# A change to a kernel

A Trainium2 kernel in raw Bass. Each change is traced through the code before it is run; then its result is given, and at the end why.

## The inputs

From the reference program:

~~~python
D_MODEL = 1024
BATCH = 1
SEQ = 2048
DEPTH = 1
EPS = 1e-6
GLA_HEADS = 4
GLA_DK = 48
GLA_DV = 96
GLA_QK_WIDTH = GLA_HEADS * GLA_DK
GLA_WIDTH = GLA_HEADS * GLA_DV
GLA_RANK = 16
GLA_GATE_NORM = 16.0
GLA_CHUNK = 64
FOX_HEADS = 6
FOX_DH = 64
FOX_WIDTH = FOX_HEADS * FOX_DH
FOX_BLOCK = 128
MEM_LEN = 256
MEM_HEADS = 4
MEM_DH = 64
MEM_WIDTH = MEM_HEADS * MEM_DH
MIX_WIDTH = GLA_WIDTH + FOX_WIDTH + MEM_WIDTH
IN_SPLITS = (GLA_QK_WIDTH, GLA_QK_WIDTH, GLA_WIDTH, GLA_RANK, GLA_WIDTH,
             FOX_WIDTH, FOX_WIDTH, FOX_WIDTH, FOX_HEADS, FOX_WIDTH,
             MEM_WIDTH, MEM_WIDTH)
IN_COLS = sum(IN_SPLITS)
kernel_name = "hymba_gla_fox_memory_block"
_drawn_inputs = setup_inputs
def setup_inputs(seed: int = 0) -> dict:
    key = jax.random.key(seed)
    ks = jax.random.split(key, 14)
    f32 = jnp.float32
    nrm = lambda k, s: jax.random.normal(k, s, f32)
    return {
        "x": nrm(ks[0], (BATCH, SEQ, D_MODEL)),
        "mem": nrm(ks[1], (BATCH, MEM_LEN, D_MODEL)),
        "norm_g": 1.0 + 0.02 * nrm(ks[2], (DEPTH, D_MODEL)),
        "w_in": nrm(ks[3], (DEPTH, D_MODEL, IN_COLS)) * D_MODEL ** -0.5,
        "w_alpha_up": nrm(ks[4], (DEPTH, GLA_RANK, GLA_QK_WIDTH)) * GLA_RANK ** -0.5,
        "b_alpha": 0.1 * nrm(ks[5], (DEPTH, GLA_QK_WIDTH)),
        "b_forget": 2.0 + 0.5 * nrm(ks[6], (DEPTH, FOX_HEADS)),
        "gla_norm_g": 1.0 + 0.02 * nrm(ks[7], (DEPTH, GLA_DV)),
        "mem_norm_g": 1.0 + 0.02 * nrm(ks[8], (DEPTH, D_MODEL)),
        "w_mem_kv": nrm(ks[9], (DEPTH, D_MODEL, 2 * MEM_WIDTH)) * D_MODEL ** -0.5,
        "w_out": nrm(ks[10], (DEPTH, MIX_WIDTH, D_MODEL)) * MIX_WIDTH ** -0.5,
        "final_norm_g": 1.0 + 0.02 * nrm(ks[11], (D_MODEL,)),
    }
def setup_inputs(seed=0):
    import zlib
    import numpy as np
    out = dict(_drawn_inputs(seed))
    spreads = {}
    factors = {'norm_g': 3.728,
     'b_alpha': 3.483,
     'gla_norm_g': 8.0,
     'mem_norm_g': 8.0,
     'final_norm_g': 2.829}
    for name, (base, spread) in spreads.items():
        noise = np.random.default_rng([zlib.crc32(name.encode()), seed]).standard_normal(out[name].shape)
        drawn = base * np.exp(spread * noise) if base else spread * noise
        out[name] = __import__('jax').numpy.asarray(drawn.astype(out[name].dtype))
    for name, factor in factors.items():
        out[name] = (out[name] * factor).astype(out[name].dtype)
    return out
~~~

## The kernel

This version passes the check below. Parts that the changes do not touch are left out, as marked.

~~~python
import concourse.bass as bass
from concourse import mybir
from contextlib import ExitStack
F32 = mybir.dt.float32
F32R = mybir.dt.float32r
BF16 = mybir.dt.bfloat16
ALU = mybir.AluOpType
ACT = mybir.ActivationFunctionType
AX = mybir.AxisListType
P = 128
D = 1024
T = 2048
M = 256
# ... lines 14 to 16 left out
CH = 512
NCH = T // CH
# ... lines 19 to 24 left out
NSPLIT, NGATE, NRAW = 8, 8, 6
# ... lines 26 to 90 left out
def memory_keys_values(nc, scr, consts, tokens, mem, mem_norm_g, w_mem_kv):
# ... lines 92 to 97 left out
    with ctx:
# ... lines 99 to 116 left out
        with nc.Block() as block:
# ... lines 118 to 202 left out
            def _(pe):
# ... lines 204 to 212 left out
                for i in range(MT):
                    for kk in range(KT):
                        pe.wait_ge(w_lo, kk // QK + 1)
                        for n, (a, b) in enumerate(PASSES):
# ... lines 217 to 219 left out
                for t in range(MT):
                    if t:
                        tokens.spread(pe, 0)
                    for kk in range(KT):
                        for n, (a, b) in enumerate(PASSES):
# ... lines 225 to 228 left out
class TokenStage:
# ... lines 230 to 329 left out
    def low_part(self, dve, hT, t):
        for n, ks in enumerate(self.parts(t)):
# ... lines 332 to 335 left out
def project_tokens(nc, scr, tk, hT, fglr, w_cols):
# ... lines 337 to 339 left out
    with ctx:
# ... lines 341 to 349 left out
        with nc.Block() as block:
# ... lines 351 to 431 left out
            def _(pe):
                for t in range(TT):
# ... lines 434 to 437 left out
                    for kk in range(KT):
# ... lines 439 to 442 left out
                        for n, (a, b) in enumerate(PASSES):
# ... lines 444 to 448 left out
                for kk in range(KT):
                    for n, (a, b) in enumerate(PASSES):
# ... lines 451 to 478 left out
def columns_and_linear_attention(nc, scr, ident, gla_mask, opening, tk, hT, fglr, w_cols, b_forget, w_alpha_up, b_alpha,
                                 gla_norm_g):
    CU = ColumnUnits
# ... lines 482 to 484 left out
    KR = HB + GLA_DK
    W2 = 2 * GLA_DV
    GV = GLA_H * GLA_DV
    RING = 4
    PAIRS = 2
# ... lines 490 to 494 left out
    QT, MB = CH // P, M // P
# ... lines 496 to 498 left out
    with ctx:
# ... lines 500 to 523 left out
        with gla_ctx:
# ... lines 525 to 533 left out
            S = [[kg.sb(f"S{r}{p}", [KR, W2]) for p in range(PAIRS)] for r in range(RING)]
            on, mx = kg.sb("on", [P, GV]), [kg.sb(f"mx{s}", [P, 3, P]) for s in range(2)]
# ... lines 536 to 540 left out
        prob = [k.sb(f"prob{s}", [P, QT, M]) for s in range(2)]
# ... lines 542 to 544 left out
        mx2 = k.sb("mx2", [P, QT])
        nm, rsum, rinv = ([k.sb(f"{n}{s}", [P, QT]) for s in range(2)] for n in ("nm", "rsum", "rinv"))
# ... lines 547 to 578 left out
        with nc.Block() as block:
            @block.sync
            def _(sp):
# ... lines 582 to 602 left out
                def load_gate(n):
                    if n >= 2:
                        sp.wait_ge(mixed, n - 1)
                    if n % NCH == 0:
                        last = NCH * (NRAW + 2) + n // NCH
                        sp.wait_ge(stored[last % 2], CU.sent_before(last + 2))
# ... lines 609 to 754 left out
            def _(pe):
# ... lines 756 to 785 left out
                def outputs(n):
# ... lines 787 to 789 left out
                    for p in range(PAIRS):
                        o = ops[:, p * W2:(p + 1) * W2]
                        for e in range(2):
# ... lines 793 to 795 left out
                            nc.tensor.matmul(o[GLA_C * e:GLA_C * (e + 1), :],
                                             qd[n % 2][:, p, GLA_C * e:GLA_C * (e + 1)], S[m % RING][p][:, :],
# ... lines 798 to 824 left out
                def memory_scores(t):
# ... lines 826 to 828 left out
                    else:
                        pe.wait_ge(m_expd, QT * t)
# ... lines 831 to 833 left out
                    for i in range(QT):
# ... lines 835 to 839 left out
                def memory_transposes(t):
                    for j in range(MB):
                        if t:
                            pe.wait_ge(m_pt_lo, MB * (t - 1) + j + 1)
                        for i in range(QT):
                            if j == 0:
                                pe.wait_ge(m_normed, QT * t + i + 1)
# ... lines 847 to 865 left out
                for u in range(CU.UNITS):
# ... lines 867 to 897 left out
                    for kk in range(KT):
                        for r, (a_, b_) in enumerate(PASSES):
# ... lines 900 to 904 left out
            def _(act):
# ... lines 906 to 969 left out
                def memory_exponentials(t):
# ... lines 971 to 974 left out
                    for i in range(QT):
# ... lines 976 to 1014 left out
            def _(dve):
# ... lines 1016 to 1072 left out
                def advance_states(n):
# ... lines 1074 to 1077 left out
                    for e in range(2):
                        m = 2 * n + e
                        for p in range(PAIRS):
                            if m:
                                dve.wait_ge(state_done, 2 * PAIRS * (m - 1) + 2 * p + 2)
                            for h in range(2):
                                rows = slice(HB * h, HB * h + GLA_DK)
                                cols = slice(h * GLA_DV, (h + 1) * GLA_DV)
                                nc.vector.scalar_tensor_tensor(
                                    S[(m + 1) % RING][p][rows, cols], S[m % RING][p][rows, cols],
# ... lines 1088 to 1090 left out
                def gated(n):
# ... lines 1092 to 1125 left out
                def memory_maxima(t, n):
                    dve.wait_ge(m_scored, 2 * t + n + 1)
                    tiles = slice(2 * n, 2 * n + 2)
                    nc.vector.tensor_reduce(mx2[:, tiles], sps[n][:, :].rearrange("p (i c) -> p i c", c=M), AX.X, ALU.max
                                            ).then_inc(m_reduced, 1)
                    dve.wait_ge(m_reduced, 2 * t + n + 1)
                    nc.vector.tensor_scalar(nm[t % 2][:, tiles], mx2[:, tiles], -MSCALE, None, ALU.mult
                                            ).then_inc(m_maxed, 1)
                def memory_invert(t):
                    dve.wait_ge(m_expd, QT * (t + 1))
                    if t >= 2:
                        dve.wait_ge(m_normed, QT * (t - 1))
# ... lines 1138 to 1149 left out
                for u in range(CU.UNITS):
# ... lines 1151 to 1157 left out
                    if n is not None:
# ... lines 1159 to 1165 left out
                        else:
                            if 0 <= n < NS:
                                advance_states(n)
                            if n >= 1:
                                gated(n - 1)
# ... lines 1171 to 1175 left out
                    now, ahead = CU.turn_at(u, 0), CU.turn_at(u, -2)
                    for n in range(2):
                        if now is not None:
                            memory_low_part(now, n)
                        if ahead is not None:
                            memory_maxima(ahead, n)
                    if ahead is not None:
                        memory_invert(ahead)
                    evacuate(u)
            @block.gpsimd
            def _(pool):
# ... lines 1187 to 1223 left out
                def clear_tiles():
# ... lines 1225 to 1229 left out
                    for r in range(RING):
                        for p in range(PAIRS):
                            pool.memset(S[r][p][:, :], 0.0).then_inc(cleared, 1)
# ... lines 1233 to 1259 left out
                def fill_opening():
                    pool.wait_ge(w_lo, NCOL)
                    pool.wait_ge(m_normed, QT * (CU.turn_at(CU.UNITS - 7, -2) + 1))
# ... lines 1263 to 1275 left out
                def memory_norm(t):
                    pool.wait_ge(m_inverted, t + 1)
                    for i in range(QT):
# ... lines 1279 to 1320 left out
class Ring:
    def __init__(self, it, per):
        self.it, self.per = it, per
    def at(self, n):
        return self.it * self.per + n
# ... lines 1326 to 1339 left out
class Head:
    def __init__(self, nc, ctx, scr, e, opening=None):
# ... lines 1342 to 1345 left out
        self.tiles = {n: k.sb(n, [P, T - CH * self.n0], F32R) for n in ("qa", "qb", "ka", "kb")}
# ... lines 1347 to 1351 left out
    def cols(self, name, c0, n=1):
        if c0 < self.n0:
            return self.opening.part(name)
        return self.tiles[name][:, (c0 - self.n0) * CH:(c0 - self.n0 + n) * CH]
# ... lines 1356 to 1362 left out
        zeroed, filled, before = self.zeroed, self.filled, c0 - self.n0
# ... lines 1364 to 1399 left out
def forgetting_attention(nc, scr, ident, ident_b, mask, opening, first, weights_out):
# ... lines 1401 to 1403 left out
    QT = CH // P
# ... lines 1405 to 1416 left out
    with ctx:
# ... lines 1418 to 1420 left out
        prob = [k.sb(f"prob{b}", [P, QT, T]) for b in range(2)]
# ... lines 1422 to 1436 left out
        names = ("pool_goes gate_scaled gate_loaded0 gate_loaded1 scored negated folded maxed expd transposed pt_hi pt_lo "
                 "weighed inverted ones_made rinv_hi rinv_lo diag_done spread low_done added scaled gated sp_goes").split()
        (pool_goes, gate_scaled, gate_loaded0, gate_loaded1, scored, negated, folded, maxed, expd, transposed, pt_hi, pt_lo,
         weighed, inverted, ones_made, rinv_hi, rinv_lo, diag_done, spread, low_done, added, scaled, gated,
         sp_goes) = map(k.sem, names)
        gate_loaded, stored = (gate_loaded0, gate_loaded1), weights_out.heads_stored
        n_scores = sum(len(list(score_units(*t))) for t in turns)
        n_keys = sum(len(list(key_units(*t))) for t in turns)
        n_turns = len(turns)
        def folds_before(t):
            return sum(QT * max(g - 1, 0) for _, g in turns[:t])
        def at_turn(t):
            return (sum(len(list(score_units(*x))) for x in turns[:t]),
                    sum(len(list(key_units(*x))) for x in turns[:t]))
        def plan(t, last):
            units = list(key_units(*turns[t]))
            ahead = [] if last and t + 1 == n_turns else list(score_units(*turns[(t + 1) % n_turns]))
            done, tiles, out = 0, 0, []
            for m in range(len(units)):
                upto = min(len(ahead), -(-len(ahead) * (m + 1) * 4 // (3 * len(units))))
                ready = (done if m + 1 < len(units) else upto) * QT // len(ahead) if ahead else 0
                out.append((units[m], list(range(done, upto)), list(range(tiles, ready))))
                done, tiles = upto, ready
            return ahead, out
# ... lines 1461 to 1466 left out
        with nc.Block() as block:
            @block.sync
            def _(sp):
# ... lines 1470 to 1494 left out
                def round_(r, last):
                    for t, (e, g) in enumerate(turns):
                        if last and t == NG + 2:
                            for b in range(2):
                                sp.wait_ge(stored[b], 16 * (r * (n_turns // 2) + (NG + 2 - b) // 2))
# ... lines 1500 to 1503 left out
                        sp.wait_ge(gated, r * n_turns + t + 1)
                        sp.sem_inc(sp_goes, 1)
# ... lines 1506 to 1508 left out
                        if t + 2 < n_turns:
                            load_gate(r, t + 2)
                        elif not last:
                            load_gate(r + 1, t + 2 - n_turns)
                        if not last and t + 2 in (n_turns // 2, n_turns):
                            sp.wait_ge(scored, r * n_scores + at_turn(t + 2)[0])
                            sp.sem_inc(sp_goes, 1)
# ... lines 1516 to 1520 left out
                        if not last and t + 1 in (n_turns // 2, n_turns):
# ... lines 1522 to 1528 left out
            def _(pe):
                def round_(r, last, prologue=False):
                    S, K, G, E = Ring(r, n_scores), Ring(r, n_keys), Ring(r, n_turns), Ring(r, QT * n_turns)
                    def scores(u, n):
                        e, g, i, c, w = u
                        if i == QT - 1 and c == 0 and e == 0:
                            pe.wait_ge(first.loaded[g], (r + 1 + n // n_scores) * 16 * (Opening.LOADS - (g == 1)))
                        if n == n_scores // 2:
                            pe.wait_ge(second.loaded[0], (r + 1) * 16 * Opening.LOADS)
                        if n >= 2:
                            pe.wait_ge(negated, S.at(n - 1))
# ... lines 1540 to 1549 left out
                    def transposes(u, n, t, q0):
                        e, g, j, i0 = u
                        pe.wait_ge(pt_lo, K.at(n - 2 if n >= 3 else 0))
                        for i in reversed(range(i0, QT)):
                            if q0:
                                pe.wait_ge(expd, E.at(QT * t + QT - i))
# ... lines 1556 to 1559 left out
                    def weigh(u, n, t, first, last):
# ... lines 1561 to 1563 left out
                        if first:
                            pe.wait_ge(added, G.at(max(t - 1, 0)))
                        for i in (HI, LO):
                            if i == HI:
                                pe.wait_ge(pt_hi, K.at(n + 1))
                            else:
                                pe.wait_ge(pt_lo, K.at(n + 1))
                            mm = nc.tensor.matmul(ops[t % 2][:, i0 * P:CH], heads[e].value(j), pT[n % PT][i][:, i0 * P:CH],
                                                  start=(first and i == HI), stop=(last and i == LO),
                                                  skip_group_check=True)
                        mm.then_inc(weighed, 1)
                    def spread_sums(t):
                        pe.wait_ge(diag_done, G.at(t + 1))
                        pe.wait_ge(scaled, G.at(t))
# ... lines 1578 to 1581 left out
                    if prologue:
                        for n, u in enumerate(score_units(*turns[0])):
# ... lines 1584 to 1586 left out
                    for t in range(n_turns):
                        k0, s1 = at_turn(t)[1], at_turn(t + 1)[0]
                        ahead, steps = plan(t, last)
                        for m, (u, made, _) in enumerate(steps):
                            transposes(u, k0 + m, t, m == 0)
                            for a in made:
                                scores(ahead[a], s1 + a)
# ... lines 1594 to 1600 left out
                    spread_sums(n_turns - 1)
# ... lines 1602 to 1604 left out
            def _(act):
                def round_(r, last, prologue=False):
                    K, G, E = Ring(r, n_keys), Ring(r, n_turns), Ring(r, QT * n_turns)
                    def exponentials(t, i):
                        w = keys_of(turns[t % n_turns][1]) - (CH - P * (i + 1))
                        act.wait_ge(maxed, E.at(QT * t + QT - i))
# ... lines 1611 to 1613 left out
                    def pt_high(u, n):
                        e, g, j, i0 = u
                        act.wait_ge(transposed, K.at(n + 1))
                        act.wait_ge(weighed, K.at(max(n - PT + 1, 0)))
                        nc.scalar.activation(pT[n % PT][HI][:, i0 * P:CH], tps[n % 3][:, i0 * P:CH], ACT.Copy
                                             ).then_inc(pt_hi, 1)
                    def low_half(t):
                        act.wait_ge(weighed, K.at(at_turn(t + 1)[1]))
                        act.wait_ge(added, G.at(t))
                        nc.scalar.activation(low[t % 2], ops[t % 2][DH * (1 - t % 2):DH * (2 - t % 2), :], ACT.Copy
                                             ).then_inc(low_done, 1)
                        act.wait_ge(spread, G.at(t + 1))
                        act.wait_ge(gated, G.at(max(t - 1, 0)))
                        nc.scalar.activation(scale[t % 2], rps[DH * (t % 2):DH * (t % 2 + 1), :], ACT.Copy).then_inc(scaled, 1)
                    if prologue:
                        for i in reversed(range(QT)):
                            exponentials(0, i)
                        return
                    for t in range(n_turns):
                        k0 = at_turn(t)[1]
                        for m, (u, _, tiles) in enumerate(plan(t, last)[1]):
                            pt_high(u, k0 + m)
                            for i in tiles:
                                exponentials(t + 1, QT - 1 - i)
                            if ends(t, m):
                                low_half(t - 1)
                    low_half(n_turns - 1)
                first.load_high(act, 0, 1, 1)
                act.wait_ge(first.filled, 2)
                first.load_sums(act, 0, 1, 1)
                round_(0, False, prologue=True)
                for s in range(2):
                    act.wait_ge(opening.stored[s], ColumnUnits.sent_before(ColumnUnits.UNITS + s))
                act.wait_ge(opening.memory_stored, 8 * ColumnUnits.TURNS)
                rounds(act, round_)
            @block.vector
            def _(dve):
                def round_(r, last, prologue=False):
                    S, K, G, E = Ring(r, n_scores), Ring(r, n_keys), Ring(r, n_turns), Ring(r, QT * n_turns)
                    def negate(u, n, t):
                        e, g, i, c, w = u
                        dve.wait_ge(scored, S.at(n + 1))
                        if t >= 1 and i == QT - 1 and c == 0:
                            dve.wait_ge(transposed, K.at(at_turn(t - 1)[1]))
                        nc.vector.tensor_scalar(prob[t % 2][:, i, c * CH:c * CH + w], sps[n % 2][:, 0:w], -SCALE, None,
                                                ALU.mult, ALU.min, accum_out=nmax[t % 2][:, i, c:c + 1]
                                                ).then_inc(negated, 1)
                    def pt_low(u, n):
                        e, g, j, i0 = u
                        dve.wait_ge(pt_hi, K.at(n + 1))
                        nc.vector.tensor_tensor(pT[n % PT][LO][:, i0 * P:CH], tps[n % 3][:, i0 * P:CH],
                                                pT[n % PT][HI][:, i0 * P:CH].bitcast(F32), ALU.subtract
                                                ).then_inc(pt_lo, 1)
                    def invert(t):
                        dve.wait_ge(expd, E.at(QT * (t + 1)))
                        dve.wait_ge(rinv_lo, G.at(max(t - 1, 0)))
                        nc.vector.reciprocal(rinv[t % 2][:, :], rsum[t % 2][:, :]).then_inc(inverted, 1)
                    def add(t):
                        dve.wait_ge(low_done, G.at(t + 1))
                        dve.wait_ge(gated, G.at(max(t - 1, 0)))
                        nc.vector.tensor_tensor(o[t % 2], ops[t % 2][DH * (t % 2):DH * (t % 2 + 1), :], low[t % 2], ALU.add
                                                ).then_inc(added, 1)
                    if prologue:
                        for n, u in enumerate(score_units(*turns[0])):
                            negate(u, n, 0)
                        return
                    for t in range(n_turns):
                        k0, s1 = at_turn(t)[1], at_turn(t + 1)[0]
                        ahead, steps = plan(t, last)
                        for m, (u, made, _) in enumerate(steps):
                            for a in made:
                                negate(ahead[a], s1 + a, t + 1)
                            pt_low(u, k0 + m)
                            if m == 0:
                                invert(t)
                            if ends(t, m):
                                add(t - 1)
                    add(n_turns - 1)
                round_(0, False, prologue=True)
                rounds(dve, round_)
            @block.gpsimd
            def _(pool):
                for g in range(1, NCH):
                    first.fill(pool, g, 1)
                second.fill(pool, 0, NCH)
                pool.wait_ge(first.filled, 2 * (NCH - 1))
                pool.wait_ge(second.filled, 2)
# ... lines 1701 to 1707 stand in the diff
                        if 0 < g and c == 0:
                            return
                        best, this = nmax[t % 2][:, i, max(c - 1, 0):max(c - 1, 0) + 1], nmax[t % 2][:, i, c:c + 1]
                        to = nm[t % 2][:, i:i + 1] if c == g else this
                        pool.wait_ge(negated, S.at(n + 1))
                        if c > 1:
                            pool.wait_ge(folded, F.at(folds_before(t) + (QT - 1 - i) * (g - 1) + c - 1))
                        pool.sem_inc(pool_goes, 1)
                        nc.gpsimd.tensor_scalar(to, this, best, None, ALU.min).then_inc(maxed if c == g else folded, 1)
                    def diagonals(t):
                        parts, sums = rparts[t % 2], rinv[t % 2]
                        pool.wait_ge(inverted, G.at(t + 1))
                        pool.wait_ge(spread, G.at(max(t - 1, 0)))
                        pool.wait_ge(gated, G.at(max(t - 1, 0)))
                        pool.sem_inc(pool_goes, 1)
                        nc.gpsimd.tensor_copy(parts[HI][:, :], sums[:, :]).then_inc(rinv_hi, 1)
                        pool.wait_ge(rinv_hi, G.at(t + 1))
                        pool.sem_inc(pool_goes, 1)
                        nc.gpsimd.tensor_tensor(parts[LO][:, :], sums[:, :], parts[HI][:, :].bitcast(F32), ALU.subtract
                                                ).then_inc(rinv_lo, 1)
                        pool.wait_ge(rinv_lo, G.at(t + 1))
                        pool.sem_inc(pool_goes, 1)
                        for i in (HI, LO):
                            mm = nc.gpsimd.tensor_tensor(
                                diag[t % 2][i][:, :, :], ident[:, :].unsqueeze(1).to_broadcast([P, QT, P]),
                                parts[i][:, :].bitcast(F32).unsqueeze(2).to_broadcast([P, QT, P]), ALU.mult)
# ... lines 1734 to 1745 stand in the diff
                        pool.sem_inc(pool_goes, 1)
                        nc.gpsimd.tensor_tensor(om[b], o[b], gate[b], ALU.mult).then_inc(gated, 1)
# ... lines 1748 to 1760 stand in the diff
    return 8 * ROUNDS * n_turns
class OutWeights:
    OWN = 3
    ORDER = [4 * g + a for g in reversed(range(NCH)) for a in range(TT // NCH)]
    def __init__(self, nc, ctx, scr, w_out, final_norm_g):
        self.nc, self.scr, self.w_out, self.final_norm_g = nc, scr, w_out, final_norm_g
        k = Pools(nc, ctx, "outw")
        self.g = k.sb("g", [P, D])
        self.raw = [k.sb(f"raw{s}", [P, D]) for s in range(self.OWN)]
        self.mix_raw = [k.sb(f"mix{s}", [P, MIX_T, P]) for s in range(2)]
        self.loaded, self.g_loaded = [k.sem(f"loaded{kk}") for kk in range(MIX_T)], k.sem("g_loaded")
        self.mix_loaded = [k.sem(f"mix_loaded{s}") for s in range(2)]
        self.heads_stored = [k.sem(f"heads_stored{s}") for s in range(2)]
    def use(self, head):
        self.raw += [self.nc.alloc_sbuf_tensor_at(f"outw_raw{kk}", [P, D], F32, offset=head.base + 4 * D * (kk - self.OWN))
                     for kk in range(self.OWN, MIX_T)]
    def load(self, sp, kk):
        sp.dma_start(self.raw[kk][:, :], self.w_out[0, kk * P:(kk + 1) * P, :]).then_inc(self.loaded[kk], 16)
    def load_mix(self, sp, n):
        sp.dma_start(self.mix_raw[n % 2][:, :, :], self.scr.mix[self.ORDER[n]]).then_inc(self.mix_loaded[n % 2], 16)
    def first_loads(self, sp):
        for kk in range(self.OWN):
            self.load(sp, kk)
        sp.dma_start(self.g[:, :], self.final_norm_g.rearrange("(a d) -> a d", a=1)[0].partition_broadcast(P)
                     ).then_inc(self.g_loaded, 16)
def project_out(nc, out, x, weights, head_stores):
    x_t = x[0].rearrange("(t p) d -> t p d", p=P)
    out_t = out[0].rearrange("(t p) d -> t p d", p=P)
    NC = D // CH
    ORDER, w_raw, mix_raw, g = weights.ORDER, weights.raw, weights.mix_raw, weights.g
    LAST = TT - 1
    ctx = ExitStack()
    with ctx:
        k = Pools(nc, ctx, "out")
        w = [k.sb(f"w{i}", [P, MIX_T, D], F32R) for i in (HI, LO)]
        mix = [[k.sb(f"mix{s}{i}", [P, MIX_T, P], F32R) for i in (HI, LO)] for s in range(2)]
        xin, y, o = ([k.sb(f"{n}{s}", [P, D]) for s in range(2)] for n in ("x", "y", "o"))
        junk = k.sb("junk", [P, D])
        st = k.sb("st", [P, 5])
        yps = [k.ps(f"yps{s}", [P, NC, CH]) for s in range(2)]
        names = ("w_hi w_lo mix_hi mix_lo x_loaded0 x_loaded1 projected added "
                 "squared summed mean_done filled rstd_done normed stored0 stored1").split()
        (w_hi, w_lo, mix_hi, mix_lo, x_loaded0, x_loaded1, projected, added,
         squared, summed, mean_done, filled, rstd_done, normed, stored0, stored1) = map(k.sem, names)
        w_loaded, mix_loaded = weights.loaded, weights.mix_loaded
        x_loaded, stored = (x_loaded0, x_loaded1), (stored0, stored1)
        def parts(n):
            return [slice(CH * c, CH * (c + 1)) for c in range(NC)] if n == LAST else [slice(0, D)]
        with nc.Block() as block:
            @block.sync
            def _(sp):
                def load_x(n):
                    sp.dma_start(xin[n % 2][:, :], x_t[ORDER[n]]).then_inc(x_loaded[n % 2], 16)
                load_x(0)
                load_x(1)
                for s in range(2):
                    sp.wait_ge(weights.heads_stored[s], head_stores)
                for n in range(2, TT):
                    sp.wait_ge(mix_lo, n - 1)
                    weights.load_mix(sp, n)
                    sp.wait_ge(added, n - 1)
                    load_x(n)
            @block.tensor
            def _(pe):
                for t in range(TT):
                    if t >= 2:
                        pe.wait_ge(added, t - 1)
                    if t:
                        pe.wait_ge(mix_lo, t + 1)
                    columns = [range(NC)] if t < LAST else [[c] for c in range(NC)]
                    for group in columns:
                        for kk in range(MIX_T):
                            for n, (a, b) in enumerate(PASSES):
                                if t == 0:
                                    pe.wait_ge(w_lo if b == LO else w_hi, kk + 1)
                                    if kk == 0:
                                        pe.wait_ge(mix_lo if a == LO else mix_hi, 1)
                                for c in group:
                                    mm = nc.tensor.matmul(yps[t % 2][:, c, :], mix[t % 2][a][:, kk, :],
                                                          w[b][:, kk, c * CH:(c + 1) * CH],
                                                          start=(kk == 0 and n == 0), stop=(kk == MIX_T - 1 and n == 2))
                        mm.then_inc(projected, 1)
            @block.vector
            def _(dve):
# ... lines 1845 to 1856 left out
                for n in range(TT):
                    s = n % 2
                    dve.wait_ge(x_loaded[s], 16 * (n // 2 + 1))
                    for i, cols in enumerate(parts(n)):
# ... lines 1861 to 1896 left out
            def _(act):
# ... lines 1898 to 1900 left out
                for n in range(TT):
                    s = n % 2
                    for i, cols in enumerate(parts(n)):
# ... lines 1904 to 1906 left out
                    for i, cols in enumerate(parts(n)):
# ... lines 1908 to 1966 left out
~~~

## The check

Each version is built for the chip and then run in the instruction-level simulator with its race detector on. The run must end, and the outputs must be finite and agree with the reference within bounds. A version can fail by a data race, a semaphore race, a deadlock, NaN or inf, wrong values, a read of memory that it has not written, or a refusal by the build. The simulator fills memory that was never written with NaN and refuses most reads of bytes that still belong to an earlier tile.

## Change 1, to the kernel above

~~~diff
--- before.py
+++ after.py
@@ -1701,7 +1701,7 @@
                 pool.memset(ones[:, :].bitcast(F32), 1.0).then_inc(ones_made, 1)
                 pool.wait_ge(ones_made, 1)
                 def round_(r, last, prologue=False):
-                    S, G = Ring(r, n_scores), Ring(r, n_turns)
+                    S, G, E = Ring(r, n_scores), Ring(r, n_turns), Ring(r, QT * n_turns)
                     F = Ring(r, folds_before(n_turns))
                     def least(u, n, t):
                         e, g, i, c, w = u
@@ -1734,12 +1734,14 @@
                         mm.then_inc(diag_done, 1)
                         pool.wait_ge(diag_done, G.at(t + 1))
                         pool.sem_inc(pool_goes, 1)
-                    def gated_output(t):
+                    def gate_scale(t):
                         b = t % 2
                         pool.wait_ge(gate_loaded[b], 16 * (r * (n_turns // 2) + t // 2 + 1))
                         pool.wait_ge(scaled, G.at(t + 1))
                         nc.gpsimd.tensor_tensor(gate[b], scale[b], gate[b], ALU.mult
                                                 ).then_inc(gate_scaled, 1)
+                    def gated_output(t):
+                        b = t % 2
                         pool.wait_ge(gate_scaled, G.at(t + 1))
                         pool.wait_ge(added, G.at(t + 1))
                         pool.wait_ge(stored[b], 16 * (r * (n_turns // 2) + t // 2))
@@ -1748,13 +1750,32 @@
                     if prologue:
                         for n, u in enumerate(score_units(*turns[0])):
                             least(u, n, 0)
+                        pool.wait_ge(maxed, QT)
                         return
                     for t in range(n_turns):
-                        diagonals(t)
-                        for a, u in enumerate(plan(t, last)[0]):
-                            least(u, at_turn(t + 1)[0] + a, t + 1)
-                        if t:
-                            gated_output(t - 1)
+                        ahead = plan(t, last)[0]
+                        tiles = len(ahead) // QT
+                        for q in range(QT):
+                            for a in range(q * tiles, (q + 1) * tiles):
+                                least(ahead[a], at_turn(t + 1)[0] + a, t + 1)
+                            if ahead:
+                                pool.wait_ge(maxed, E.at(QT * (t + 1) + q + 1))
+                                pool.sem_inc(pool_goes, 1)
+                            if q == 0 and t >= 2:
+                                gate_scale(t - 2)
+                                pool.wait_ge(gate_scaled, G.at(t - 1))
+                                pool.sem_inc(pool_goes, 1)
+                            if q == 1 and t >= 2:
+                                gated_output(t - 2)
+                                pool.wait_ge(gated, G.at(t - 1))
+                                pool.sem_inc(pool_goes, 1)
+                            if q == 2:
+                                diagonals(t)
+                    pool.wait_ge(maxed, E.at(QT * (n_turns + (not last))))
+                    pool.sem_inc(pool_goes, 1)
+                    gate_scale(n_turns - 2)
+                    gated_output(n_turns - 2)
+                    gate_scale(n_turns - 1)
                     gated_output(n_turns - 1)
                 round_(0, False, prologue=True)
                 rounds(pool, round_)
~~~

### Trace

1. The diff, hunk by hunk.
- Hunk 1: adds `E = Ring(r, QT * n_turns)` to the Pool `round_`; used for `maxed` thresholds.
- Hunk 2: splits `gated_output` into `gate_scale` (waits `gate_loaded`, `scaled`; writes `gate[b]`; increments `gate_scaled`) and `gated_output` (waits `gate_scaled`, `added`, `stored`; writes `om[b]`; increments `gated`).
- Hunk 3: adds a prologue wait `maxed >= QT`; splits the `least` calls into QT = 4 groups, each followed by a `maxed` wait; moves `diagonals(t)` from the head of turn t to after group q = 2; moves gating from turn t-1 to turn t-2 (q = 0, q = 1); adds a tail that gates two turns. No buffer or shape changes.

2. Do the new `maxed` counts hold? `least` increments `maxed` only `if c == g`, once per tile i. With `i == QT - 1 and c == 0` as the first unit and `(QT - 1 - i) * (g - 1)` in the fold count, units run tile by tile, g+1 per tile. So `tiles = len(ahead) // QT` = g+1 and each group q ends in one `maxed` increment. The prologue gives 4. Turn 0, q = 0: wait 4·1+1 = 5; q = 3: 8. Tail, not last: `E.at(QT * (n_turns + 1))` is the value of t = n_turns-1, q = 3; in the last round `ahead` is empty and the wait is QT·n_turns. `score_units` is left out; on the printed order, Pool meets these waits with its own increments.

3. What does each Pool step in turn t need from other engines?
- `least(ahead[a])`: `negated >= S.at(n + 1)`, from DVE in turn t.
- `gate_scale(t-2)`: `scaled >= t-1`, from ACT `low_half(t-2)`, run in ACT turn t-1, needing `spread >= t-1`.
- `gated_output(t-2)`: `added >= t-1`, from DVE `add(t-2)` in DVE turn t-1.
- `diagonals(t)`: `inverted >= t+1`, `spread >= t-1`, `gated >= t-1`. The last is now produced at q = 1 of the same turn, ahead of q = 2, so that wait is met.

4. Who waits on `gated`, which now arrives one turn later? DVE `add(t-1)` in turn t: `dve.wait_ge(gated, G.at(max(t - 2, 0)))`, which needs `gated_output(t-3)`, run in Pool turn t-1, q = 1. ACT `low_half(t-1)` has the same threshold. Pool reaches turn t-1, q = 1 after the negates of DVE turn t-1, which precede. No cycle here. For `invert(t)`: `rinv_lo >= t-1` needs `diagonals(t-2)`, long before.

5. Who waits on `diag_done`? PE `spread_sums(t)`: `diag_done >= t+1`. The call inside the loop stands in left-out lines 1594 to 1600; the tail `spread_sums(n_turns - 1)` and ACT's `if ends(t, m): low_half(t - 1)` point to `spread_sums(t-1)` in PE turn t. It needs `diagonals(t-1)`, at Pool turn t-1, q = 2, which needs three groups of scores from PE turn t-1, `inverted >= t` from DVE turn t-1 at m = 0, and the gating of t-3. All precede PE turn t. `scaled >= t-1` comes from ACT turn t-1. The tail `spread_sums(n_turns-1)` needs Pool's last turn, q = 2, fed by PE's last turn. Closed by that order.

6. Does gating inside the q loop block the `maxed` stream that ACT needs? Turn t, q = 0: `gate_scale(t-2)` needs ACT's `low_half(t-2)` of turn t-1. Of Pool's increments, ACT in turn t-1 waits only for `maxed` of Pool turn t-1 and `gated >= t-3`; it also waits for `spread(t-2)` (PE turn t-1). ACT finishes turn t-1 without Pool turn t. `gated_output(t-2)` needs DVE turn t-1 and `stored[b] >= 16·((t-2)//2)`, the store of turn t-4, which SP issues after `gated >= t-3`. These producers all lie earlier.

7. Does the SP chain close a cycle? SP at turn τ waits `gated >= τ+1`, then `load_gate(τ+2)`. `gate_scale(t-2)` needs gate t-2, loaded at SP turn t-4 after `gated_output(t-4)` in Pool turn t-2: met. The head reloads follow. At τ+2 = n_turns, SP waits `gated >= n_turns-1`, that is `gated_output(n_turns-2)`, and then `scored >= r * n_scores + at_turn(n_turns)[0]`, followed by left-out lines 1516 to 1520.

8. Where does `gated_output(n_turns-2)` now run? In the tail, after all `least` calls of turn n_turns-1 and `pool.wait_ge(maxed, E.at(QT * (n_turns + 1)))`. Before the change it ran at the end of turn n_turns-1, also after that turn's `least` calls. Those calls need scores of next round's turn 0, whose first unit waits `first.loaded[g] >= (r + 1 + n // n_scores) * ...`, the reload of head `first`. At τ+2 = n_turns//2, `scored` reaches the end of the first half's scores, so head `first` (first half) reloads there; at τ+2 = n_turns head `second` reloads, needed at `n == n_scores // 2` of round r+1. The half-way case: SP turn h-2 (h = n_turns//2) needs `gated_output(h-2)`, now at Pool turn h, q = 1; SP turn h-1 needs Pool turn h+1. The reloaded `first` is needed in PE turn n_turns-1; with `NG + 2` a valid turn and h about NCH = 4, that is turn 7, after 4 and 5. The end case now runs in the tail, after that turn's `least` calls as before; `gated_output(n_turns-1)` is unmoved. No cycle on the printed waits.

9. Are buffer reuses still ordered?
- `scale[b]`: read by `gate_scale(t)`, rewritten by `low_half(t+2)` after `gated >= t+1`; `gated_output(t)` waits `gate_scaled >= t+1`. Ordered.
- `o[b]`: `add(t+2)` waits `gated >= t+1`.
- `gate[b]`: reloaded after SP's `gated` wait; `om[b]` keeps its `stored` wait.
- `diag`, `rparts`: `spread >= t-1` is kept; `rinv` is kept by `rinv_lo`.
- `nmax[(t+1)%2]`, `nm[(t+1)%2]`: DVE `negate` for turn t+1 overwrites `nmax` read by Pool for turn t-1; it waits `transposed >= at_turn(t)[1]`-type counts, behind `expd`, behind `maxed`. Pool's `nm` write follows `negated`, the same chain. Neither depended on `diagonals` coming first.

10. Same-engine neighbours. The Trainium skill, GPSIMD Engine Reference, states that consecutive Pool instructions are no barrier between cores. In the tail, `gated_output(n-2)` writes `om[b]`, then `gate_scale(n-1)` writes `gate[1-b]`: disjoint. Each dependent pair has its wait.

11. Can different increments meet a wait? `gate_scaled`: in the tail the second increment follows the wait for the first inside `gated_output(n-2)`. `gated`: two tail increments have no `gated` wait between them, but `gate_scaled >= n_turns` lies between; whether that completion covers the earlier Pool instruction the Trainium skill does not say beyond per-core order. `maxed` increments are now more tightly serialised. At round start, `diagonals(0)` waits `gated >= G.at(0)`, the full tail count.

12. Weighing. No deadlock cycle and no unordered buffer follows from the printed lines. The riskiest points are the two tail increments of `gated`, separated by `pool.wait_ge(gate_scaled, G.at(t + 1))`, and the delayed read of `gate[b]` and `o[b]`, closed by `dve.wait_ge(gated, G.at(max(t - 1, 0)))` and SP's `gated` wait. A semaphore race or a cycle through left-out PE and SP lines remains possible. The forecast is a pass.

Verdict before the run: it passes the check (chance of passing: 70 in 100).

### Result

The version failed with a data race.

~~~text
RaceCondition: Serialization hazard (Pool instruction with Q7 core 0 reading SBUF partitions 64-79 then Pool instruction with Q7 core 4 reading SBUF partitions 64-79): the earlier instruction is Pool instruction #444 and engine Pool is only synchronized with Pool instructions through #443 when the current instruction issues; two Q7 cores both reading, or both writing, the same 16 SBUF partitions at the same time can corrupt data and hang the Pool engine (seen on trn2 hardware). Make the Pool engine wait for the earlier instruction's completion before it issues the current one.
Earlier instruction:
I-13245 :  PL TensorTensor out=[dt.float32@fox_om_set+32768:[[512, 64], [1, 512]]] in=[dt.float32@fox_o_set+32768:[[512, 64], [1, 512]], dt.float32@fox_gate_set+32768:[[512, 64], [1, 512]]] op=AluOpType.mult  update:S[fox_gated]++1
Current instruction:
I-12526 :  PL TensorScalarPtr out=[dt.float32@fox_nm1_set+3:[[4, 128], [1, 1]]] in=[dt.float32@fox_nmax1_set+13:[[16, 128], [1, 1]], dt.float32@fox_nmax1_set+12:[[16, 128], [1, 1]]] op0=AluOpType.min reverse0=False op1=AluOpType.bypass reverse1=False apply_transpose=False is_tensor_scalar_addr=False is_scalar_tensor_tensor=False is_tensor_tensor_scan=False negate_second_output=False  update:S[fox_maxed]++1
~~~

## Trying a fix

The earlier instruction writes `om` from `o` and `gate` at partition 64, so it is `gated_output` with b = 1; its cores count from 64, so core 0 reads partitions 64-79. The current one is `least` for i = 3, c = g = 1, an odd turn's first tile; it starts at partition 0, so core 4 reads 64-79. Inside the loop a `gated` wait follows each gating. The tail's last call, `gated_output(n_turns - 1)`, has none. Turn 0 of the next round opened with `diagonals(0)` and its wait for `gated >= G.at(0)`; the change moved that call to `if q == 2`, behind `least` for turn 1. Step 11 still relies on it at round start. The repair must wait for #444's completion before the next round; the tail is the one place where this wait is missing.

~~~diff
--- before.py
+++ after.py
@@ -1778,4 +1778,6 @@
                     gate_scale(n_turns - 1)
                     gated_output(n_turns - 1)
+                    pool.wait_ge(gated, G.at(n_turns))
+                    pool.sem_inc(pool_goes, 1)
                 round_(0, False, prologue=True)
                 rounds(pool, round_)
~~~

`G.at(n_turns)` is the count that the round's last gating brings, so Pool waits only for its own increment and no cycle arises. It equals the next round's `G.at(0)`. The other tail pair without a wait, `gated_output(n_turns - 2)` and `gate_scale(n_turns - 1)`, touches different partition halves. The added `pool_goes` increment follows the existing pattern. What remains is a fault hidden behind the first, in the later gating or in left-out lines. Chance of passing: 85 in 100.

The patched version passed the check.

The run confirms that the added wait removes the reported fault and that no other shows; the patched version was not run on a chip. It cures the fault and keeps the whole reordering. It gives up the overlap of the round's last gating with the next round's first `least`, which the original also excluded. "must wait for #444's completion before the next round" is too narrow: a wait at the head of `round_`, before its first `least`, would also do.

## Why change 1 failed

The rule comes from the message: two Q7 cores must not both read, or both write, the same 16 SBUF partitions at once, even in different tensors. Before the change, `diagonals(t)` at the head of turn 0 held Pool until the previous round's last multiply had completed. On trn2 such a meeting has been seen to corrupt data and hang the engine, as the message says; whether the two cores meet depends on timing.

The trace in hindsight. Step 11 is false: "At round start, `diagonals(0)` waits `gated >= G.at(0)`, the full tail count." Step 1 had recorded the move to after group q = 2, and step 3 listed the wait `gated >= t-1` that went with it, but only asked whether it would be met; no step asked what it had guarded at the head of the turn.

Step 10 checked Pool neighbours only inside the tail and judged them by shared data. It never visited the pair across the round boundary. The diff showed the gap: inside the loop each gating is followed by a wait on its own semaphore, while nothing follows the last call of the tail. The slice `DH * (t % 2):DH * (t % 2 + 1)` in `add` hinted at operands from partition 64 on odd turns.

The pair named in step 12, two tail increments of `gated`, stands unchanged in the patched version and was not the fault.

To carry over. When Pool work in raw Bass is reordered, list the waits that move with each block, and check the last instruction of a round against the first of the next. Where two Pool instructions both read, or both write, some of the same partitions and their operands start at different partitions, in either order, check for a completion wait between them even if they share no tensor.
